# A change to a kernel

A Trainium2 kernel in Tile for eight cores. Each change is traced through the code before it is run; then its result is given, and at the end why.

## The inputs

From the reference program:

~~~python
D_MODEL = 1024
BATCH = 1
SEQ = 2048
DEPTH = 1
CTX_LEN = 256
GRID_W = 64
ROPE_THETA = 10000.0
Q_BLOCK = 128
LN_EPS = 1e-5
RMS_EPS = 1e-6
SUBLN_EPS = 1e-5
MLA_HEADS = 8
MLA_NOPE = 64
MLA_ROPE = 32
MLA_V = 64
MLA_Q_LORA = 384
MLA_KV_LORA = 256
MLA_WIDTH = MLA_HEADS * MLA_V
MLA_SCALE = (MLA_NOPE + MLA_ROPE) ** -0.5
DIFF_HEADS = 4
DIFF_HD = 64
DIFF_WIDTH = DIFF_HEADS * 2 * DIFF_HD
DIFF_SCALE = DIFF_HD ** -0.5
IN_SPLITS = (
    MLA_Q_LORA,
    MLA_KV_LORA,
    MLA_ROPE,
    MLA_WIDTH,
    DIFF_WIDTH,
    DIFF_WIDTH,
    DIFF_WIDTH,
    DIFF_WIDTH,
    2 * D_MODEL,
)
N_IN = sum(IN_SPLITS)
IN_OFFSETS = tuple(int(o) for o in np.cumsum(IN_SPLITS)[:-1])
ALPHA = (2 * DEPTH) ** 0.25
BETA = (8 * DEPTH) ** -0.25
kernel_name = "hybrid_mla_diffattn_dit_layer"
_drawn_inputs = setup_float32
def setup_float32(seed: int = 0) -> dict:
    key = jax.random.key(0)
    ks = jax.random.split(key, 20)
    nrm = lambda k, shape, s: jax.random.normal(k, shape, jnp.float32) * s
    L, D = DEPTH, D_MODEL
    return {
        "x": nrm(ks[0], (BATCH, SEQ, D), 1.0),
        "c": nrm(ks[1], (BATCH, D), 1.0),
        "ctx": nrm(ks[2], (BATCH, CTX_LEN, D), 1.0),
        "c_ctx": nrm(ks[3], (D,), 1.0),
        "w_mod": nrm(ks[4], (L, D, 3 * D), 0.5 * D ** -0.5),
        "b_mod": nrm(ks[5], (L, 3 * D), 0.01),
        "w_in": nrm(ks[6], (L, D, N_IN), D ** -0.5),
        "mla_q_norm": 1.0 + nrm(ks[7], (L, MLA_Q_LORA), 0.01),
        "mla_kv_norm": 1.0 + nrm(ks[8], (L, MLA_KV_LORA), 0.01),
        "w_uq": nrm(ks[9], (L, MLA_Q_LORA, MLA_HEADS * (MLA_NOPE + MLA_ROPE)), MLA_Q_LORA ** -0.5),
        "w_ukv": nrm(ks[10], (L, MLA_KV_LORA, MLA_HEADS * (MLA_NOPE + MLA_V)), MLA_KV_LORA ** -0.5),
        "diff_lambda": nrm(ks[11], (L, 4, DIFF_HD), 0.1),
        "diff_subln": 1.0 + nrm(ks[12], (L, 2 * DIFF_HD), 0.01),
        "w_oa": nrm(ks[13], (L, MLA_WIDTH, D), BETA * MLA_WIDTH ** -0.5),
        "w_ob": nrm(ks[14], (L, DIFF_WIDTH, D), BETA * DIFF_WIDTH ** -0.5),
        "w_out": nrm(ks[15], (L, D, D), BETA * D ** -0.5),
        "ln_g": 1.0 + nrm(ks[16], (L, D), 0.01),
        "ln_b": nrm(ks[17], (L, D), 0.01),
    }
def setup_float32(seed=0):
    import zlib
    import numpy as np
    out = dict(_drawn_inputs(seed))
    spreads = {}
    factors = {'ctx': 8.0,
     'c_ctx': 8.0,
     'b_mod': 8.0,
     'mla_q_norm': 8.0,
     'mla_kv_norm': 8.0,
     'w_uq': 8.0,
     'w_ukv': 6.794,
     'diff_lambda': 8.0,
     'diff_subln': 64.0,
     'w_oa': 6.748,
     'ln_g': 31.871,
     'ln_b': 32.84,
     'w_ob': 3.148}
    for name, (base, spread) in spreads.items():
        noise = np.random.default_rng([zlib.crc32(name.encode()), seed]).standard_normal(out[name].shape)
        drawn = base * np.exp(spread * noise) if base else spread * noise
        out[name] = __import__('jax').numpy.asarray(drawn.astype(out[name].dtype))
    for name, factor in factors.items():
        out[name] = (out[name] * factor).astype(out[name].dtype)
    return out
def setup_inputs():
    return {k: jnp.asarray(v).astype(jnp.bfloat16) for k, v in setup_float32(0).items()}
~~~

## The kernel

This version passes the check below. Parts that the changes do not touch are left out, as marked.

~~~python
import numpy as np
from contextlib import ExitStack
from concourse import mybir
import concourse.bass as bass
from concourse.kernels.custom_comms.mesh import tile_mesh_allgather_device, tile_mesh_alltoall_device
F32 = mybir.dt.float32
R32 = mybir.dt.float32r
BF = mybir.dt.bfloat16
ACT = mybir.ActivationFunctionType
ALU = mybir.AluOpType
AX = mybir.AxisListType
ALL = ("core_a", "core_b", "hbm")
GROUPS = [list(range(8))]
MLA_SCALE = 96.0 ** -0.5
DIFF_SCALE = 64.0 ** -0.5
ALPHA = 2.0 ** 0.25
def input_shard_spec():
    return {
        "x": (None, ALL, None),
        "w_mod": (None, None, ALL),
        "b_mod": (None, ALL),
    }
def _rope_rows(d_dim, half, tok):
    inv = 10000.0 ** (-np.arange(half, dtype=np.float64) / half)
    pos = [tok // 64, tok % 64]
    ang = np.zeros((d_dim, len(tok)))
    for d in range(d_dim):
        ang[d] = pos[d // (2 * half)] * inv[d % half]
    return np.cos(ang), np.sin(ang)
def _rope_perm(d_dim, half):
    p = np.zeros((d_dim, d_dim))
    for d in range(d_dim):
        if d % (2 * half) < half:
            p[d + half, d] = -1.0
        else:
            p[d - half, d] = 1.0
    return p
def kernel(tc, ins, outs):
    import ml_dtypes
# ... lines 40 to 43 left out
    for r in range(8):
# ... lines 45 to 47 left out
        td.append(np.tile(np.stack([cd, sd], 1)[:, :, None, :], (2, 1, 2, 1)))
        tq.append(np.tile(np.stack([cq_, sq_], 1), (4, 1, 1)))
# ... lines 50 to 55 left out
    cst_d = nc.inline_tensor(cst.astype(bf16), name="cst_d")
    w_in = ins["w_in"][0].rearrange("(k p) n -> p k n", p=128)
    E = mybir.EngineType
    with ExitStack() as st:
        per = st.enter_context(tc.sbuf_pool(name="per", bufs=1, side="left"))
        wgp = st.enter_context(tc.sbuf_pool(name="wgp", bufs=4, side="left"))
        wk = st.enter_context(tc.sbuf_pool(name="wk", bufs=2, side="left"))
        PE_ = tc.sbuf_pool(name="pe", bufs=1, side="right")
        pe = PE_.__enter__()
        WS = tc.sbuf_pool(name="wsm", bufs=3, side="right")
        wsm = WS.__enter__()
        PA = tc.sbuf_pool(name="pa", bufs=1, side="right")
        pa_ = PA.__enter__()
        PG = tc.psum_pool(name="psg0", bufs=8)
        psg0 = PG.__enter__()
        gen_pool = [psg0]
        MS = tc.manual_schedule(engines={E.PE, E.DVE, E.Activation, E.Pool, E.SP})
        MS.__enter__()
        pid = nc.sync.partition_id()
        pid_pe = nc.tensor.partition_id()
        pid_act = nc.scalar.partition_id()
        def gen(shape, dtype=F32, name="g"):
            return gen_pool[0].tile(shape, dtype, name=name, tag="g")
        def wtile(n, name="wg"):
            return wgp.tile([128, 8, n], BF, name=name, tag="wg")
        def stile(shape, name):
            return wsm.tile(shape, BF, name=name, tag="ws")
        def hold(t, src):
            nc.vector.tensor_copy(t, src)
        cin = per.tile([128, 2, 8], BF, name="cin")
        nc.sync.dma_start(out=cin[:, 0, :], in_=ins["c"][0].rearrange("(p k) -> p k", k=8))
        nc.sync.dma_start(out=cin[:, 1, :], in_=ins["c_ctx"].rearrange("(p k) -> p k", k=8))
        bm = per.tile([1, 384], BF, name="bm")
        nc.sync.dma_start(out=bm[:], in_=ins["b_mod"][0:1, :])
        wm = stile([128, 8, 384], "wm")
        nc.sync.dma_start(out=wm[:], in_=ins["w_mod"][0].rearrange("(p k) n -> p k n", k=8))
        xo = per.tile([128, 2, 1024], BF, name="xo")
        nc.sync.dma_start(out=xo[:], in_=ins["x"][0].rearrange("(i p) d -> p i d", p=128))
        cstb = per.tile([128, 3, 128], BF, name="cstb")
        nc.sync.dma_start(out=cstb[:], in_=cst_d[:, :, :])
        idb, prd = cstb[:, 0, :], cstb[:, 1, :]
        co = pa_.tile([128, 2, 1024], BF, name="co")
        nc.sync.dma_start(out=co[:], in_=ins["ctx"][0].rearrange("(i p) d -> p i d", p=128))
        QTd = per.tile([128, 2048], BF, name="QTd")
        KTd = per.tile([128, 2304], BF, name="KTd")
        Vd = per.tile([128, 18, 129], BF, name="Vd")
        QT = per.tile([97, 2048], R32, name="QT")
        KT = per.tile([97, 2304], R32, name="KT")
        Vm = per.tile([128, 18, 65], BF, name="Vm")
        onf = pe.tile([128, 768], F32, name="onf")
        nc.gpsimd.memset(onf[:], 1.0)
        one4 = per.tile([1, 2, 2], BF, name="one4")
        nc.vector.memset(one4[:], 0.0)
        nc.vector.memset(one4[:, :, 0:1], 1.0)
        onesb = per.tile([128, 128], BF, name="onesb")
        nc.vector.memset(onesb[:], 1.0)
        nc.vector.memset(Vd[:, 0:2, 128:129], 1.0)
        nc.vector.memset(Vm[:, 0:2, 64:65], 1.0)
        nc.vector.memset(QTd[64:128, :], 0.0)
        nc.vector.memset(KTd[64:128, :], 1.0)
        ones = pe.tile([128, 2], R32, name="ones")
        nc.vector.tensor_copy(ones[:], onf[:, 0:2])
        th = per.tile([128, 2, 8], F32, name="th")
        nc.scalar.activation(th[:], cin[:], ACT.Tanh, scale=0.5)
        s2 = per.tile([128, 2, 8], F32, name="s2")
        nc.vector.scalar_tensor_tensor(s2[:], th[:], 1.0, cin[:], op0=ALU.add, op1=ALU.mult)
        nc.vector.tensor_scalar(s2[:], s2[:], 0.5, None, op0=ALU.mult)
        sc = per.tile([128, 8, 2, 2], BF, name="sc")
        nc.vector.tensor_copy(sc[:, :, :, 0], s2[:].rearrange("p v k -> p k v"))
        nc.vector.tensor_tensor(sc[:, :, :, 1], s2[:].rearrange("p v k -> p k v"), sc[:, :, :, 0], op=ALU.subtract)
        for j in range(3):
            nc.vector.tensor_copy(KT[96:97, j * 768:(j + 1) * 768], onf[96:97, :])
        pm = gen([128, 3, 2, 2])
        for j in range(3):
# ... lines 130 to 132 left out
        m6 = per.tile([128, 3, 2], F32, name="m6")
        nc.vector.tensor_reduce(m6[:], pm[:], axis=AX.X, op=ALU.add)
        mod8 = per.tile([128, 8, 6], F32, name="mod8")
        tile_mesh_allgather_device(tc, mod8[:], m6[:].rearrange("p j v -> p (j v)"), "R p f -> S p R f", replica_groups=GROUPS)
        src = m6[0:1, 0, 0:1]
        qnb = pe.tile([128, 5], BF, name="qnb")
        wc1 = stile([128, 8, 288], "wc1")
        wc2 = stile([128, 8, 384], "wc2")
        tabd = pe.tile([128, 2, 2, 256], BF, name="tabd")
        tabq = pe.tile([128, 2, 256], F32, name="tabq")
# ... lines 143 to 156 left out
        idf = per.tile([128, 128], F32, name="idf")
        nc.vector.tensor_copy(idf[:], idb)
        prq = pe.tile([128, 128], R32, name="prq")
        nc.vector.tensor_copy(prq[:], cstb[:, 2, :])
        xT = pa_.tile([128, 2, 8, 128], BF, name="xT")
        cT = pa_.tile([128, 2, 8, 128], BF, name="cT")
# ... lines 163 to 172 left out
        mod = per.tile([128, 24, 2], F32, name="mod")
        nc.vector.tensor_copy(mod[:].rearrange("p b v -> p (b v)"), mod8[:].rearrange("p r s -> p (r s)"))
        nc.vector.tensor_scalar(mod[:, 8:16, :], mod[:, 8:16, :], 1.0, None, op0=ALU.add)
        wcR = pa_.tile([128, 8, 672], R32, name="wcR")
        hr = pa_.tile([128, 8, 512], R32, name="hr")
        hball = per.tile([128, 8, 512], BF, name="hball")
# ... lines 179 to 185 left out
        craw = pa_.tile([128, 2, 512], F32, name="craw")
# ... lines 187 to 193 left out
        for t in range(2):
            csq = wk.tile([128, 512], R32, name="csq", tag="w1")
# ... lines 196 to 198 left out
        kraw = pa_.tile([128, 256], R32, name="kraw")
# ... lines 200 to 204 left out
        qn = pe.tile([128, 5], F32, name="qn")
        nc.vector.tensor_copy(qn[:], qnb[:])
        cqR = pe.tile([128, 3, 256], R32, name="cqR")
        csqq = []
        for t in range(3):
# ... lines 210 to 212 left out
            csq = wk.tile([128, 256], R32, name="csq", tag=("w2", "w2", "w3")[t])
# ... lines 214 to 224 left out
        ka = pa_.tile([128, 256], F32, name="ka")
        kb = pa_.tile([128, 256], F32, name="kb")
        krs = pe.tile([128, 256], R32, name="krs")
        def rsqrt(dst, src, n, eps, t):
            I32 = mybir.dt.int32
            x = src
            if n is not None:
                nc.vector.tensor_scalar(t[1], src, 1.0 / n, eps, op0=ALU.mult, op1=ALU.add)
                x = t[1]
            nc.vector.tensor_scalar(dst.bitcast(I32), x.bitcast(I32), 1, None, op0=ALU.logical_shift_right)
            nc.vector.tensor_scalar(dst.bitcast(I32), dst.bitcast(I32), -1, 0x5F3759DF, op0=ALU.mult, op1=ALU.add)
            for _ in range(3):
                nc.vector.scalar_tensor_tensor(t[0], dst, -0.5, x, op0=ALU.mult, op1=ALU.mult)
                nc.vector.tensor_tensor(t[0], t[0], dst, op=ALU.mult)
                nc.vector.scalar_tensor_tensor(dst, t[0], 1.5, dst, op0=ALU.add, op1=ALU.mult)
        sK = pe.tile([64, 8, 256], BF, name="sK")
        sQ = pe.tile([64, 8, 256], BF, name="sQ")
        sV = pe.tile([128, 8, 2, 129], BF, name="sV")
        sMV = pe.tile([128, 8, 2, 65], BF, name="sMV")
        nc.gpsimd.memset(sV[:, :, :, 128:129], 1.0)
        nc.gpsimd.memset(sMV[:, :, :, 64:65], 1.0)
        def qk_mm(w, jj):
            pq_ = gen([128, 2, 256])
            for b in range(2):
                j = 2 * jj + b
                for k in range(8):
                    nc.tensor.matmul(pq_[:, b, :], w[:, k, j * 128:(j + 1) * 128], hball[:, k, 256:512], start=(k == 0), stop=(k == 7))
            qk = wk.tile([128, 2, 256], BF, name="qk", tag="w1")
            nc.scalar.copy(qk[:], pq_[:])
            t1 = wk.tile([128, 2, 256], BF, name="t1", tag="w2")
            nc.vector.tensor_tensor(t1[:], qk[:], tabd[:, 0], op=ALU.mult)
            return qk, t1, jj
        def qk_rope(st_, dst):
            qk, t1, jj = st_
            pr = gen([128, 2, 256])
            nc.tensor.matmul(pr[:], prd, qk[:], start=True, stop=True)
            t2 = wk.tile([128, 2, 256], BF, name="t2", tag="w3")
            nc.vector.tensor_tensor(t2[:], pr[:], tabd[:, 1], op=ALU.mult)
            for o in range(2):
                nc.vector.tensor_tensor(dst[:, 4 * jj + o:4 * jj + o + 3:2, :], t1[64 * o:64 * o + 64], t2[64 * o:64 * o + 64], op=ALU.add)
# ... lines 265 to 268 left out
        rc6 = pe.tile([128, 3, 6], F32, name="rc6")
# ... lines 270 to 275 left out
        for i in range(6):
            dg = pa_.tile([128, 128], F32, name=f"dgr{i}")
# ... lines 278 to 285 left out
        ckv = pe.tile([128, 2, 512], R32, name="ckv")
        for t in range(2):
            nc.vector.scalar_tensor_tensor(ckv[:, t, :], craw[:, t, :], qn[:, 3 + t:4 + t], rkv[:], op0=ALU.mult, op1=ALU.mult)
        rq = pe.tile([128, 256], F32, name="rq")
# ... lines 290 to 296 left out
        PS = tc.sbuf_pool(name="ps", bufs=1, side="right")
        ps_ = PS.__enter__()
        sMK = ps_.tile([64, 8, 256], R32, name="sMK")
        sMQ = ps_.tile([96, 8, 256], R32, name="sMQ")
        wcr = ps_.tile([128, 2, 128], R32, name="wcr")
        nc.scalar.copy(wcr[:], wukv[:, :, bass.ds(pid_act, 1), :].rearrange("p k o n -> p k (o n)"))
        wuqR = ps_.tile([128, 3, 768], R32, name="wuqR")
        wukvR = ps_.tile([128, 2, 1024], R32, name="wukvR")
# ... lines 305 to 309 left out
        for k in range(3):
            nc.gpsimd.tensor_copy(wuqR[:, k, 0:256].rearrange("p (h n) -> p h n", h=8), wuq[:, k, :, 64:96])
            nc.gpsimd.tensor_copy(wuqR[:, k, 256:768].rearrange("p (h n) -> p h n", h=8), wuq[:, k, :, 0:64])
        def v_mm(t):
            pv = gen([128, 4, 128])
            for k in range(8):
                nc.tensor.matmul(pv[:].rearrange("p a b -> p (a b)"), hball[:, k, 256 + t * 128:384 + t * 128], wdv[:, k, :], start=(k == 0), stop=(k == 7))
            nc.scalar.copy(sV[:, 0::2, t, 0:128], pv[:])
            nc.vector.tensor_copy(sV[:, 1::2, t, 0:128], pv[:])
        v_mm(0)
        qk_rope(b1, sQ)
        v_mm(1)
        def exchange(pairs):
            with tc.collective(replica_groups=GROUPS, shared_outs=[o for o, _ in pairs], sems=len(pairs)) as cc:
                for (o, i), sem in zip(pairs, cc.sems):
                    if len(i.shape) == 3:
                        cc.remote_dma_broadcast_einops(o, i, remote_sem=sem, rearrange="R p S f -> S p R f")
                    else:
                        cc.remote_dma_broadcast_einops(o, i, remote_sem=sem, repeat="R p f -> S p R f")
                for (o, _), sem in zip(pairs, cc.sems):
                    cc.wait_inc(sem, 16, acquire=[o])
# ... lines 331 to 333 left out
        for jj in range(2):
# ... lines 335 to 341 left out
        for t in range(2):
# ... lines 343 to 345 left out
            nc.scalar.copy(sMV[:, :, t, 0:64], pv[:])
        pr_ = gen([128, 2, 256])
        for b in range(2):
            for k in range(3):
                nc.tensor.matmul(pr_[:, b, :], wuqR[:, k, b * 128:(b + 1) * 128], cqR[:, k, :], start=(k == 0), stop=(k == 2))
        qraw = wk.tile([128, 2, 256], R32, name="qraw", tag="w1")
        nc.scalar.copy(qraw[:], pr_[:])
        rqt = ps_.tile([128, 2, 2, 256], F32, name="rqt")
# ... lines 354 to 356 left out
        ta = wk.tile([128, 2, 256], F32, name="ta", tag="w2")
        nc.vector.tensor_tensor(ta[:], qraw[:], rqt[:, 0], op=ALU.mult)
        pns = []
        for jj in range(2):
            pn = gen([128, 2, 256])
            for b in range(2):
                j = 2 * jj + b
                for k in range(3):
                    nc.tensor.matmul(pn[:, b, :], wuqR[:, k, 256 + j * 128:384 + j * 128], cqR[:, k, :], start=(k == 0), stop=(k == 2))
            pns.append(pn)
        prt = gen([128, 2, 256])
        nc.tensor.matmul(prt[:], prq[:], qraw[:], start=True, stop=True)
        for jj in range(2):
            for b in range(2):
                for o in range(2):
                    nc.vector.tensor_tensor(sMQ[0:64, 2 * (2 * jj + b) + o, :], pns[jj][64 * o:64 * o + 64, b, :], rq[64 * o:64 * o + 64], op=ALU.mult)
        tb = wk.tile([128, 2, 256], F32, name="tb", tag="w3")
        nc.vector.tensor_tensor(tb[:], prt[:], rqt[:, 1], op=ALU.mult)
        for hh in range(4):
            nc.vector.tensor_tensor(sMQ[64:96, hh:hh + 5:4, :], ta[32 * hh:32 * hh + 32], tb[32 * hh:32 * hh + 32], op=ALU.add)
        exchange([(KT[64:96, 256:2304].rearrange("d (r i) -> d r i", r=8), krs[64:96]),
                  (KT[0:64, 256:2304].rearrange("d (r i) -> d r i", r=8), sMK[:]),
                  (Vm[:, 2:18, :].rearrange("p (r t) d -> p r (t d)", r=8), sMV[:].rearrange("p h t d -> p h (t d)")),
                  (QT[0:96, :].rearrange("d (r i) -> d r i", r=8), sMQ[:])])
        pkc = gen([64, 256])
        for k in range(8):
            nc.tensor.matmul(pkc[:], wdk[:, k, bass.ds(pid_pe * 64, 64)], hball[:, k, 0:256], start=(k == 0), stop=(k == 7))
        nc.scalar.copy(KTd[0:64, 0:256], pkc[:])
        pv = gen([128, 2, 128])
        for i in range(2):
            for k in range(8):
                nc.tensor.matmul(pv[:, i, :], hball[:, k, i * 128:(i + 1) * 128], wdv[:, k, bass.ds((pid_pe // 2) * 128, 128)], start=(k == 0), stop=(k == 7))
        nc.scalar.copy(Vd[:, 0:2, 0:128], pv[:])
        pkn = gen([128, 256])
        for k in range(2):
            nc.tensor.matmul(pkn[:], wcr[:, k, :], ckv[:, k, 0:256], start=(k == 0), stop=(k == 1))
        nc.scalar.copy(KT[0:64, 0:256], pkn[0:64, :])
        pvm = gen([128, 2, 64])
        for i in range(2):
            for k in range(2):
                nc.tensor.matmul(pvm[:, i, :], ckv[:, k, i * 128:(i + 1) * 128], wcr[:, k, 64:128], start=(k == 0), stop=(k == 1))
        nc.scalar.copy(Vm[:, 0:2, 0:64], pvm[:])
        MS.__exit__(None, None, None)
        wgs = {}
        def gate_load(b):
            base = (672, 2720, 3232, 3744, 4256, 4768)[b]
            wgs[b] = wtile(512)
            hold(wgs[b][0:1, 0, 0:1], sV[0:1, 7, 1, 0:1] if b == 0 else wgs[b - 1][0:1, 7, 511:512])
            nc.sync.dma_start(out=wgs[b][:], in_=w_in[:, :, base:base + 512])
        gate_load(0)
        PS.__exit__(None, None, None)
        WS.__exit__(None, None, None)
        PE_.__exit__(None, None, None)
        PG.__exit__(None, None, None)
        p2 = st.enter_context(tc.sbuf_pool(name="p2", bufs=1, side="left"))
        pp = st.enter_context(tc.sbuf_pool(name="pp", bufs=3, side="left"))
        pst = st.enter_context(tc.psum_pool(name="pst", bufs=2))
        psa = st.enter_context(tc.psum_pool(name="psa", bufs=2))
        psg = st.enter_context(tc.psum_pool(name="psg", bufs=2))
        gen_pool[0] = psg
        gT = p2.tile([128, 8, 256], BF, name="gT")
        thT = p2.tile([128, 16, 256], BF, name="thT")
        def gate_unit(b, jj):
            pg = gen([128, 2, 256])
            for i in range(2):
                j = 2 * jj + i
                for k in range(8):
                    nc.tensor.matmul(pg[:, i, :], wgs[b][:, k, j * 128:(j + 1) * 128], hball[:, k, 256:512], start=(k == 0), stop=(k == 7))
            j0 = b * 4 + 2 * jj
            if b < 2:
                tg = wk.tile([128, 2, 256], F32, name="tg", tag="w2")
                nc.scalar.activation(tg[:], pg[:], ACT.Tanh, scale=0.5)
                nc.vector.scalar_tensor_tensor(gT[:, j0:j0 + 2, :], tg[:], 1.0, pg[:], op0=ALU.add, op1=ALU.mult)
            else:
                nc.scalar.activation(thT[:, j0 - 8:j0 - 6, :], pg[:], ACT.Tanh, scale=0.5)
        for b in range(1, 6):
            gate_load(b)
        fo = st.enter_context(tc.sbuf_pool(name="fo", bufs=1, side="right"))
        woab = fo.tile([128, 8, 1024], BF, name="woab")
        wout = fo.tile([128, 8, 1024], BF, name="wout")
        nc.sync.dma_start(out=woab[:, 4:8, :], in_=ins["w_ob"][0].rearrange("(k p) n -> p k n", p=128))
        nc.sync.dma_start(out=woab[:, 0:4, :], in_=ins["w_oa"][0].rearrange("(k p) n -> p k n", p=128))
        nc.sync.dma_start(out=wout[:], in_=ins["w_out"][0].rearrange("(k p) n -> p k n", p=128))
        sub = per.tile([128, 1], F32, name="sub")
        subb = per.tile([128, 1], BF, name="subb")
        nc.sync.dma_start(out=subb[:], in_=ins["diff_subln"][0].rearrange("(p o) -> p o", o=1))
        lng = fo.tile([128, 1024], BF, name="lng")
        lnb = fo.tile([128, 1024], BF, name="lnb")
        nc.sync.dma_start(out=lng[:], in_=ins["ln_g"][0].partition_broadcast(128))
        nc.sync.dma_start(out=lnb[:], in_=ins["ln_b"][0].partition_broadcast(128))
        dl = fo.tile([128, 4, 64], BF, name="dl")
        nc.sync.dma_start(out=dl[:].rearrange("p a b -> p (a b)"), in_=ins["diff_lambda"][0].rearrange("a b -> (a b)").partition_broadcast(128))
        nlam = per.tile([128, 1], F32, name="nlam")
        gbc = fo.tile([128, 1024], BF, name="gbc")
        def prep_lam():
            nc.vector.tensor_scalar(sub[:], subb[:], 0.5 * (1.0 - (0.8 - 0.6)), None, op0=ALU.mult)
            lp = fo.tile([128, 2, 64], F32, name="lp")
            nc.vector.tensor_tensor(lp[:], dl[:, 0::2, :], dl[:, 1::2, :], op=ALU.mult)
            ls = fo.tile([128, 2], F32, name="ls")
            nc.vector.tensor_reduce(ls[:], lp[:], axis=AX.X, op=ALU.add)
            le = fo.tile([128, 2], F32, name="le")
            nc.scalar.activation(le[:], ls[:], ACT.Exp)
            nc.vector.tensor_tensor(nlam[:], le[:, 1:2], le[:, 0:1], op=ALU.subtract)
            nc.vector.tensor_scalar(nlam[:], nlam[:], -(0.8 - 0.6), None, op0=ALU.add)
        def prep_wob(k):
            nc.vector.tensor_scalar(woab[:, 4 + k, :], woab[:, 4 + k, :], sub[:], None, op0=ALU.mult)
        def prep_gate(h):
            pgb = gen([128, 4, 128])
            for j in range(4):
                dg = wk.tile([128, 128], BF, name="dg")
                nc.vector.tensor_scalar(dg[:], idb, mod[:, 16 + h * 4 + j, 0:1], 0.5, op0=ALU.mult, op1=ALU.mult)
                nc.tensor.matmul(pgb[:, j, :], onesb[:], dg[:], start=True, stop=True)
            nc.vector.tensor_copy(gbc[:, h * 512:(h + 1) * 512], pgb[:].rearrange("p a b -> p (a b)"))
        def prep_wout(k):
            nc.vector.tensor_tensor(wout[:, k, :], wout[:, k, :], gbc[:], op=ALU.mult)
        def chunk(Q, rows, c):
            return Q[0:rows, :].rearrange("d (r p i) -> d p r i", r=8, p=2)[:, c // 2, 4 * (c % 2):4 * (c % 2) + 4, :]
        HD = dict(Q=QTd, K=KTd, mr=64, sr=128, V=Vd, dv=128, scale=DIFF_SCALE)
        HM = dict(Q=QT, K=KT, mr=96, sr=97, V=Vm, dv=64, scale=MLA_SCALE)
        nmt = {}
        def max_unit(H, c, qt):
            key = (H["dv"], c)
            if key not in nmt:
                nmt[key] = wk.tile([128, 4], F32, name="nm")
            nm = nmt[key]
            mx = wk.tile([128, 5], F32, name="mx")
            q0 = (4 * (c % 2) + qt) * 256 + (c // 2) * 128
            for g in range(5):
                n = 512 if g < 4 else 256
                pm_ = gen([128, 512])
                nc.tensor.matmul(pm_[:, 0:n], H["Q"][0:H["mr"], q0:q0 + 128], H["K"][0:H["mr"], g * 512:g * 512 + n], start=True, stop=True)
                nc.vector.tensor_reduce(mx[:, g:g + 1], pm_[:, 0:n], axis=AX.X, op=ALU.max)
            nc.vector.tensor_reduce(nm[:, qt:qt + 1], mx[:], axis=AX.X, op=ALU.max, negate=True)
        def max_end(H, c):
            nm = nmt[(H["dv"], c)]
            ptm = gen([1, 4, 128])
            for qt in range(4):
                nc.tensor.transpose(ptm[:, qt, :], nm[:, qt:qt + 1], idf[:])
            r = H["mr"]
            nc.vector.tensor_copy(chunk(H["Q"], r + 1, c)[r:r + 1], ptm[:])
        oD = [p2.tile([128, 8, 128], BF, name=f"oD{p}") for p in range(2)]
        oM = [p2.tile([128, 8, 64], BF, name=f"oM{p}") for p in range(2)]
        rD = [p2.tile([128, 8, 128], BF, name=f"rD{p}") for p in range(2)]
        rM = [p2.tile([128, 8, 64], BF, name=f"rM{p}") for p in range(2)]
        fs = {}
        def norm_d(p):
            od = fo.tile([128, 4, 128], F32, name="od")
            nc.vector.scalar_tensor_tensor(od[:], rD[p][:, 1::2, :], nlam[:], rD[p][:, 0::2, :], op0=ALU.mult, op1=ALU.add)
            sq = fo.tile([128, 4, 128], F32, name="sq")
            nc.vector.tensor_tensor(sq[:], od[:], od[:], op=ALU.mult)
            ms = fo.tile([128, 4], F32, name="ms")
            nc.vector.tensor_reduce(ms[:], sq[:], axis=AX.X, op=ALU.add)
            mt = fo.tile([128, 3, 4], F32, name="mt")
            rsqrt(mt[:, 2], ms[:], 128.0, 1e-5, (mt[:, 0], mt[:, 1]))
            odn = fo.tile([128, 4, 128], BF, name=f"odn{p}")
            for h in range(4):
                nc.vector.tensor_scalar(odn[:, h, :], od[:, h, :], mt[:, 2, h:h + 1], None, op0=ALU.mult)
            fs["odn", p] = odn
        def trans(p, m):
            if m == 0:
                fs["oT", p] = fo.tile([128, 8, 128], BF, name=f"oT{p}")
            oT = fs["oT", p]
            ptt = gen([128, 4, 128], BF)
            lo = 4 - 4 * m
            for t in range(4):
                src = fs["odn", p][:, t, :] if m == 0 else rM[p][:, 2 * t:2 * t + 2, :].rearrange("p a b -> p (a b)")
                nc.tensor.transpose(ptt[:, t, :], src, idb)
            nc.vector.tensor_tensor(oT[:, lo:lo + 4, :], ptt[:], gT[:, lo:lo + 4, p * 128:(p + 1) * 128], op=ALU.mult)
        def branch(p, m, h):
            if (m, h) == (0, 0):
                fs["ub", p] = fo.tile([128, 8, 128], BF, name=f"ub{p}")
                fs["uT", p] = fo.tile([128, 8, 128], BF, name=f"uT{p}")
            oT, ub, uT = fs["oT", p], fs["ub", p], fs["uT", p]
            lo = 4 - 4 * m
            pa = gen([128, 4, 128])
            for j in range(4):
                dc = (h * 4 + j) * 128
                for k in range(4):
                    nc.tensor.matmul(pa[:, j, :], woab[:, lo + k, dc:dc + 128], oT[:, lo + k, :], start=(k == 0), stop=(k == 3))
            hs = slice(h * 4, h * 4 + 4)
            if m == 0:
                nc.vector.scalar_tensor_tensor(ub[:, hs, :], thT[:, 8 + h * 4:12 + h * 4, p * 128:(p + 1) * 128], 1.0, pa[:], op0=ALU.add, op1=ALU.mult)
            else:
                ua = fo.tile([128, 4, 128], BF, name="ua")
                nc.vector.scalar_tensor_tensor(ua[:], thT[:, hs, p * 128:(p + 1) * 128], 1.0, pa[:], op0=ALU.add, op1=ALU.mult)
                nc.vector.tensor_tensor(uT[:, hs, :], ua[:], ub[:, hs, :], op=ALU.add)
        og = fo.tile([128, 8, 1024], BF, name="og")
        def zhalf(p, h):
            if h == 0:
                fs["z"] = fo.tile([128, 1024], F32, name="z")
                fs["zs"] = fo.tile([128, 12], F32, name="zs")
            z, zs, uT = fs["z"], fs["zs"], fs["uT", p]
            zq = fo.tile([128, 512], BF, name="zq")
            pz = gen([128, 512])
            for j in range(8):
                nc.tensor.matmul(pz[:], uT[:, j, :], wout[:, j, h * 512:(h + 1) * 512], start=(j == 0), stop=(j == 7))
            nc.vector.scalar_tensor_tensor(z[:, h * 512:(h + 1) * 512], xo[:, p, h * 512:(h + 1) * 512], ALPHA, pz[:], op0=ALU.mult, op1=ALU.add, accum_out=zs[:, h:h + 1])
            nc.scalar.activation(zq[:], z[:, h * 512:(h + 1) * 512], ACT.Square, accum_out=zs[:, 2 + h:3 + h])
        def lnorm(p):
            z, zs = fs["z"], fs["zs"]
            nc.vector.tensor_tensor(zs[:, 4:5], zs[:, 0:1], zs[:, 1:2], op=ALU.add)
            nc.vector.tensor_scalar(zs[:, 4:5], zs[:, 4:5], 1.0 / 1024, None, op0=ALU.mult)
            nc.vector.tensor_tensor(zs[:, 5:6], zs[:, 2:3], zs[:, 3:4], op=ALU.add)
            nc.vector.tensor_tensor(zs[:, 6:7], zs[:, 4:5], zs[:, 4:5], op=ALU.mult)
            nc.vector.scalar_tensor_tensor(zs[:, 7:8], zs[:, 5:6], 1.0 / 1024, zs[:, 6:7], op0=ALU.mult, op1=ALU.subtract)
            rsqrt(zs[:, 8:9], zs[:, 7:8], 1.0, 1e-5, (zs[:, 9:10], zs[:, 10:11]))
            zn = fo.tile([128, 1024], BF, name="zn")
            nc.vector.tensor_scalar(zn[:], z[:], zs[:, 4:5], zs[:, 8:9], op0=ALU.subtract, op1=ALU.mult)
            nc.vector.tensor_tensor(zn[:], zn[:], lng[:], op=ALU.mult)
            nc.vector.tensor_tensor(zn[:], zn[:], lnb[:], op=ALU.add)
            tile_mesh_allgather_device(tc, og[:], zn[:], "R p f -> S p R f", replica_groups=GROUPS)
            nc.sync.dma_start(out=out[0].rearrange("(r a i) d -> a i r d", r=8, a=2)[p], in_=og[:])
        chunks = [(HD, c) for c in range(4)] + [(HM, c) for c in range(4)]
        U = lambda f, *a: (lambda: f(*a))
        fill = [[] for _ in range(8)]
        for n in range(8):
            if n < 7:
                H, c = chunks[n + 1]
                fill[n] += [U(max_unit, H, c, qt) for qt in range(4)] + [U(max_end, H, c)]
        for i, (b, jj) in enumerate([(b, jj) for b in range(1, 6) for jj in range(2)]):
            fill[(0, 0, 1, 1, 2, 2, 3, 3, 4, 4)[i]].append(U(gate_unit, b, jj))
        fill[2] += [prep_lam] + [U(prep_wob, k) for k in range(4)]
        fill[4] += [U(norm_d, 0), U(prep_gate, 0), U(prep_gate, 1)] + [U(prep_wout, k) for k in range(8)]
        fill[5] += [U(norm_d, 1)]
        fill[5] += [U(trans, p, 0) for p in range(2)] + [U(branch, p, 0, h) for p in range(2) for h in range(2)]
        fill[7] += [U(trans, 0, 1), U(branch, 0, 1, 0), U(branch, 0, 1, 1), U(zhalf, 0, 0), U(zhalf, 0, 1), U(lnorm, 0)]
        groups = [(n, g) for n in range(8) for g in range(9)]
        pts = {}
        pos = {}
        def s_group(i):
            n, g = groups[i]
            H, c = chunks[n]
            ps = pst.tile([128, 2, 4, 128], F32, name="ps")
            for j in range(2):
                kt = 2 * g + j
                nc.tensor.matmul(ps[:, j], H["K"][0:H["sr"], kt * 128:(kt + 1) * 128], chunk(H["Q"], H["sr"], c), start=True, stop=True)
            pts[i] = pp.tile([128, 2, 4, 128], BF, name="pt")
            nc.scalar.activation(pts[i][:], ps[:], ACT.Exp, scale=H["scale"])
        def pv_group(i):
            n, g = groups[i]
            H, c = chunks[n]
            dv = H["dv"]
            per_bank = 4 if dv == 64 else 2
            if g == 0:
                pos[n] = [psa.tile([128, per_bank, dv + 1], F32, name="po") for _ in range(4 // per_bank)]
            pt = pts.pop(i)
            for j in range(2):
                kt = 2 * g + j
                for qt in range(4):
                    nc.tensor.matmul(pos[n][qt // per_bank][:, qt % per_bank, :], pt[:, j, qt, :], H["V"][:, kt, :],
                                     start=(kt == 0 and qt % per_bank == 0), stop=(kt == 17), skip_group_check=True)
            if g < 8:
                return
            rc = wk.tile([128, 4], F32, name="rc")
            for bk in range(4 // per_bank):
                nc.vector.reciprocal(rc[:, bk * per_bank:(bk + 1) * per_bank], pos[n][bk][:, :, dv])
            for qt in range(4):
                po = pos[n][qt // per_bank][:, qt % per_bank, 0:dv]
                r = 4 * (c % 2) + qt
                if dv == 128:
                    nc.vector.tensor_scalar(oD[c // 2][:, r, :], po, rc[:, qt:qt + 1], None, op0=ALU.mult)
                else:
                    nc.vector.tensor_scalar(oM[c // 2][:, r, :], po, rc[:, qt:qt + 1], 0.5, op0=ALU.mult, op1=ALU.mult)
            if c % 2 == 1:
                o, r = (oD, rD) if dv == 128 else (oM, rM)
                tile_mesh_alltoall_device(tc, r[c // 2][:], o[c // 2][:], replica_groups=GROUPS)
        gate_unit(0, 0)
        for qt in range(4):
            max_unit(HD, 0, qt)
        max_end(HD, 0)
        gate_unit(0, 1)
        s_group(0)
        for i, (n, g) in enumerate(groups):
            if i + 1 < len(groups):
                s_group(i + 1)
            u = fill[n]
            for f in u[len(u) * g // 8:len(u) * (g + 1) // 8]:
                f()
            pv_group(i)
        trans(1, 1)
        for h in range(2):
            branch(1, 1, h)
        for h in range(2):
            zhalf(1, h)
        lnorm(1)
~~~

## The check

Each version is built for the chip and then run in the instruction-level simulator with its race detector on. The run must end, and the outputs must be finite and agree with the reference within bounds. A version can fail by a data race, a semaphore race, a deadlock, NaN or inf, wrong values, a read of memory that it has not written, or a refusal by the build. The simulator fills memory that was never written with NaN and refuses most reads of bytes that still belong to an earlier tile. Tile gives a tile its slot at its first write; tiles of one tag take their slots in the order in which the code first writes them, while other ready work may be reordered; a deadlock over slots is found when the kernel is built. The race detector takes semaphore waits and drains, with what follows from them, as order. Queue order serves between TensorE's matmuls and transposes, except in the row-tile case below; on another engine it does not order a compute instruction's write after an earlier compute instruction's read, whatever the distance. It also counts as data races, when nothing orders them, two engines on one PSUM bank and 32-partition quadrant, reads included; two matmuls from different row tiles of one tiling mode into one bank and quadrant; and two Pool instructions in which different Q7 cores both read or both write the same 16 partitions, the cores being counted from each operand's start partition. A wait on an engine's compute instruction covers its earlier compute instructions. Most reads of SBUF or PSUM bytes last written under another tensor's name are refused, padding included.

## Change 1, to the kernel above

~~~diff
--- before.py
+++ after.py
@@ -69,8 +69,7 @@
         PG = tc.psum_pool(name="psg0", bufs=8)
         psg0 = PG.__enter__()
         gen_pool = [psg0]
-        MS = tc.manual_schedule(engines={E.PE, E.DVE, E.Activation, E.Pool, E.SP})
-        MS.__enter__()
+        st.enter_context(tc.manual_schedule(engines={E.PE, E.DVE, E.Activation, E.Pool, E.SP}))
         pid = nc.sync.partition_id()
         pid_pe = nc.tensor.partition_id()
         pid_act = nc.scalar.partition_id()
@@ -396,13 +395,15 @@
             for k in range(2):
                 nc.tensor.matmul(pvm[:, i, :], ckv[:, k, i * 128:(i + 1) * 128], wcr[:, k, 64:128], start=(k == 0), stop=(k == 1))
         nc.scalar.copy(Vm[:, 0:2, 0:64], pvm[:])
-        MS.__exit__(None, None, None)
         wgs = {}
+        scr = per.tile([1, 16], BF, name="scr")
+        def after(i, src):
+            nc.sync.dma_start(out=scr[0:1, i:i + 1], in_=src)
         def gate_load(b):
             base = (672, 2720, 3232, 3744, 4256, 4768)[b]
             wgs[b] = wtile(512)
-            hold(wgs[b][0:1, 0, 0:1], sV[0:1, 7, 1, 0:1] if b == 0 else wgs[b - 1][0:1, 7, 511:512])
             nc.sync.dma_start(out=wgs[b][:], in_=w_in[:, :, base:base + 512])
+        after(0, sV[0:1, 7, 1, 0:1])
         gate_load(0)
         PS.__exit__(None, None, None)
         WS.__exit__(None, None, None)
@@ -429,14 +430,24 @@
                 nc.vector.scalar_tensor_tensor(gT[:, j0:j0 + 2, :], tg[:], 1.0, pg[:], op0=ALU.add, op1=ALU.mult)
             else:
                 nc.scalar.activation(thT[:, j0 - 8:j0 - 6, :], pg[:], ACT.Tanh, scale=0.5)
-        for b in range(1, 6):
-            gate_load(b)
         fo = st.enter_context(tc.sbuf_pool(name="fo", bufs=1, side="right"))
         woab = fo.tile([128, 8, 1024], BF, name="woab")
         wout = fo.tile([128, 8, 1024], BF, name="wout")
+        for b in range(1, 4):
+            after(b, wgs[b - 1][0:1, 7, 511:512])
+            gate_load(b)
+        after(4, wgs[3][0:1, 7, 511:512])
         nc.sync.dma_start(out=woab[:, 4:8, :], in_=ins["w_ob"][0].rearrange("(k p) n -> p k n", p=128))
+        after(5, woab[0:1, 7, 1023:1024])
+        gate_load(4)
+        after(6, wgs[4][0:1, 7, 511:512])
         nc.sync.dma_start(out=woab[:, 0:4, :], in_=ins["w_oa"][0].rearrange("(k p) n -> p k n", p=128))
-        nc.sync.dma_start(out=wout[:], in_=ins["w_out"][0].rearrange("(k p) n -> p k n", p=128))
+        after(7, woab[0:1, 3, 1023:1024])
+        gate_load(5)
+        after(8, wgs[5][0:1, 7, 511:512])
+        for i in range(2):
+            nc.sync.dma_start(out=wout[:, 4 * i:4 * i + 4, :], in_=ins["w_out"][0].rearrange("(k p) n -> p k n", p=128)[:, 4 * i:4 * i + 4, :])
+            after(9 + i, wout[0:1, 4 * i + 3, 1023:1024])
         sub = per.tile([128, 1], F32, name="sub")
         subb = per.tile([128, 1], BF, name="subb")
         nc.sync.dma_start(out=subb[:], in_=ins["diff_subln"][0].rearrange("(p o) -> p o", o=1))
@@ -471,15 +482,13 @@
             nc.vector.tensor_tensor(wout[:, k, :], wout[:, k, :], gbc[:], op=ALU.mult)
         def chunk(Q, rows, c):
             return Q[0:rows, :].rearrange("d (r p i) -> d p r i", r=8, p=2)[:, c // 2, 4 * (c % 2):4 * (c % 2) + 4, :]
-        HD = dict(Q=QTd, K=KTd, mr=64, sr=128, V=Vd, dv=128, scale=DIFF_SCALE)
-        HM = dict(Q=QT, K=KT, mr=96, sr=97, V=Vm, dv=64, scale=MLA_SCALE)
-        nmt = {}
-        def max_unit(H, c, qt):
-            key = (H["dv"], c)
-            if key not in nmt:
-                nmt[key] = wk.tile([128, 4], F32, name="nm")
-            nm = nmt[key]
-            mx = wk.tile([128, 5], F32, name="mx")
+        HD = dict(i=0, Q=QTd, K=KTd, mr=64, sr=128, V=Vd, dv=128, scale=DIFF_SCALE)
+        HM = dict(i=1, Q=QT, K=KT, mr=96, sr=97, V=Vm, dv=64, scale=MLA_SCALE)
+        nmax = p2.tile([128, 2, 4, 4], F32, name="nmax")
+        xmax = p2.tile([128, 5], F32, name="xmax")
+        rcp = p2.tile([128, 4], F32, name="rcp")
+        def max_full(H, c, qt):
+            nm, mx = nmax[:, H["i"], c], xmax
             q0 = (4 * (c % 2) + qt) * 256 + (c // 2) * 128
             for g in range(5):
                 n = 512 if g < 4 else 256
@@ -487,8 +496,14 @@
                 nc.tensor.matmul(pm_[:, 0:n], H["Q"][0:H["mr"], q0:q0 + 128], H["K"][0:H["mr"], g * 512:g * 512 + n], start=True, stop=True)
                 nc.vector.tensor_reduce(mx[:, g:g + 1], pm_[:, 0:n], axis=AX.X, op=ALU.max)
             nc.vector.tensor_reduce(nm[:, qt:qt + 1], mx[:], axis=AX.X, op=ALU.max, negate=True)
+        def max_ctx(H, c, u):
+            pm_ = gen([128, 2, 256])
+            for i in range(2):
+                q0 = (4 * (c % 2) + 2 * u + i) * 256 + (c // 2) * 128
+                nc.tensor.matmul(pm_[:, i, :], H["Q"][0:H["mr"], q0:q0 + 128], H["K"][0:H["mr"], 0:256], start=True, stop=True)
+            nc.vector.tensor_reduce(nmax[:, H["i"], c, 2 * u:2 * u + 2], pm_[:], axis=AX.X, op=ALU.max, negate=True)
         def max_end(H, c):
-            nm = nmt[(H["dv"], c)]
+            nm = nmax[:, H["i"], c]
             ptm = gen([1, 4, 128])
             for qt in range(4):
                 nc.tensor.transpose(ptm[:, qt, :], nm[:, qt:qt + 1], idf[:])
@@ -567,72 +582,127 @@
             tile_mesh_allgather_device(tc, og[:], zn[:], "R p f -> S p R f", replica_groups=GROUPS)
             nc.sync.dma_start(out=out[0].rearrange("(r a i) d -> a i r d", r=8, a=2)[p], in_=og[:])
         chunks = [(HD, c) for c in range(4)] + [(HM, c) for c in range(4)]
-        U = lambda f, *a: (lambda: f(*a))
-        fill = [[] for _ in range(8)]
-        for n in range(8):
-            if n < 7:
-                H, c = chunks[n + 1]
-                fill[n] += [U(max_unit, H, c, qt) for qt in range(4)] + [U(max_end, H, c)]
-        for i, (b, jj) in enumerate([(b, jj) for b in range(1, 6) for jj in range(2)]):
-            fill[(0, 0, 1, 1, 2, 2, 3, 3, 4, 4)[i]].append(U(gate_unit, b, jj))
-        fill[2] += [prep_lam] + [U(prep_wob, k) for k in range(4)]
-        fill[4] += [U(norm_d, 0), U(prep_gate, 0), U(prep_gate, 1)] + [U(prep_wout, k) for k in range(8)]
-        fill[5] += [U(norm_d, 1)]
-        fill[5] += [U(trans, p, 0) for p in range(2)] + [U(branch, p, 0, h) for p in range(2) for h in range(2)]
-        fill[7] += [U(trans, 0, 1), U(branch, 0, 1, 0), U(branch, 0, 1, 1), U(zhalf, 0, 0), U(zhalf, 0, 1), U(lnorm, 0)]
+        ptr = p2.tile([128, 2, 2, 128], BF, name="ptr")
+        okf = p2.tile([128, 8, 4], BF, name="okf")
         groups = [(n, g) for n in range(8) for g in range(9)]
         pts = {}
         pos = {}
-        def s_group(i):
-            n, g = groups[i]
-            H, c = chunks[n]
+        def scores(H, c, g):
             ps = pst.tile([128, 2, 4, 128], F32, name="ps")
             for j in range(2):
                 kt = 2 * g + j
                 nc.tensor.matmul(ps[:, j], H["K"][0:H["sr"], kt * 128:(kt + 1) * 128], chunk(H["Q"], H["sr"], c), start=True, stop=True)
-            pts[i] = pp.tile([128, 2, 4, 128], BF, name="pt")
-            nc.scalar.activation(pts[i][:], ps[:], ACT.Exp, scale=H["scale"])
+            pt = pp.tile([128, 2, 4, 128], BF, name="pt")
+            nc.scalar.activation(pt[:], ps[:], ACT.Exp, scale=H["scale"])
+            return pt
+        def accumulate(H, po, pt, g):
+            per_bank = 4 // len(po)
+            for j in range(2):
+                kt = 2 * g + j
+                for qt in range(4):
+                    nc.tensor.matmul(po[qt // per_bank][:, qt % per_bank, :], pt[:, j, qt, :], H["V"][:, kt, :],
+                                     start=(kt == 0 and qt % per_bank == 0), stop=(kt == 17), skip_group_check=True)
+        def finish(H, c, po, qts=range(4), rc=None):
+            dv, per_bank = H["dv"], len(qts) // len(po)
+            rc = wk.tile([128, 4], F32, name="rc") if rc is None else rc
+            for bk in range(len(po)):
+                nc.vector.reciprocal(rc[:, bk * per_bank:(bk + 1) * per_bank], po[bk][:, :, dv])
+            for i, qt in enumerate(qts):
+                o = po[i // per_bank][:, i % per_bank, 0:dv]
+                r = 4 * (c % 2) + qt
+                if dv == 128:
+                    nc.vector.tensor_scalar(oD[c // 2][:, r, :], o, rc[:, i:i + 1], None, op0=ALU.mult)
+                else:
+                    nc.vector.tensor_scalar(oM[c // 2][:, r, :], o, rc[:, i:i + 1], 0.5, op0=ALU.mult, op1=ALU.mult)
+        def s_group(i):
+            n, g = groups[i]
+            H, c = chunks[n]
+            pts[i] = scores(H, c, g)
         def pv_group(i):
             n, g = groups[i]
             H, c = chunks[n]
-            dv = H["dv"]
-            per_bank = 4 if dv == 64 else 2
             if g == 0:
-                pos[n] = [psa.tile([128, per_bank, dv + 1], F32, name="po") for _ in range(4 // per_bank)]
-            pt = pts.pop(i)
-            for j in range(2):
-                kt = 2 * g + j
-                for qt in range(4):
-                    nc.tensor.matmul(pos[n][qt // per_bank][:, qt % per_bank, :], pt[:, j, qt, :], H["V"][:, kt, :],
-                                     start=(kt == 0 and qt % per_bank == 0), stop=(kt == 17), skip_group_check=True)
-            if g < 8:
-                return
-            rc = wk.tile([128, 4], F32, name="rc")
-            for bk in range(4 // per_bank):
-                nc.vector.reciprocal(rc[:, bk * per_bank:(bk + 1) * per_bank], pos[n][bk][:, :, dv])
-            for qt in range(4):
-                po = pos[n][qt // per_bank][:, qt % per_bank, 0:dv]
-                r = 4 * (c % 2) + qt
-                if dv == 128:
-                    nc.vector.tensor_scalar(oD[c // 2][:, r, :], po, rc[:, qt:qt + 1], None, op0=ALU.mult)
-                else:
-                    nc.vector.tensor_scalar(oM[c // 2][:, r, :], po, rc[:, qt:qt + 1], 0.5, op0=ALU.mult, op1=ALU.mult)
-            if c % 2 == 1:
-                o, r = (oD, rD) if dv == 128 else (oM, rM)
-                tile_mesh_alltoall_device(tc, r[c // 2][:], o[c // 2][:], replica_groups=GROUPS)
+                nb = 1 if H["dv"] == 64 else 2
+                pos[n] = [psa.tile([128, 4 // nb, H["dv"] + 1], F32, name="po") for _ in range(nb)]
+            po = pos[n]
+            accumulate(H, po, pts.pop(i), g)
+            if g == 8:
+                finish(H, c, po)
+                if n < 7:
+                    per_bank = 4 // len(po)
+                    for bk in range(len(po)):
+                        nc.vector.tensor_scalar(okf[:, n, bk * per_bank:(bk + 1) * per_bank], po[bk][:, :, H["dv"]], 1e30, None, op0=ALU.is_lt)
+        flg = {}
+        def flag(lo, hi):
+            w = (hi - lo) * 4
+            pf = gen([1, w])
+            nc.tensor.matmul(pf[:], onesb[:, 0:1], okf[:, lo:hi, :].rearrange("p a b -> p (a b)"), start=True, stop=True)
+            fs_ = p2.tile([1, 2], F32, name=f"fs{lo}")
+            nc.vector.tensor_reduce(fs_[:, 0:1], pf[:], axis=AX.X, op=ALU.add)
+            fi = p2.tile([1, 1], mybir.dt.int32, name=f"fi{lo}")
+            nc.vector.tensor_scalar(fi[:], fs_[:, 0:1], 128.0 * w - 0.5, None, op0=ALU.is_lt)
+            flg[lo] = fi
+        def redo(lo, hi):
+            v = nc.values_load(flg[lo][0:1, 0:1], min_val=0, max_val=1)
+            with tc.If(v > 0):
+                for n in range(lo, hi):
+                    H, c = chunks[n]
+                    for qt in range(4):
+                        max_full(H, c, qt)
+                    max_end(H, c)
+                    for hq in range(2):
+                        po = gen([128, 2, H["dv"] + 1])
+                        for g in range(9):
+                            ps = gen([128, 2, 2, 128])
+                            for j in range(2):
+                                kt = 2 * g + j
+                                nc.tensor.matmul(ps[:, j], H["K"][0:H["sr"], kt * 128:(kt + 1) * 128], chunk(H["Q"], H["sr"], c)[:, 2 * hq:2 * hq + 2, :], start=True, stop=True)
+                            nc.scalar.activation(ptr[:], ps[:], ACT.Exp, scale=H["scale"])
+                            for j in range(2):
+                                for i in range(2):
+                                    nc.tensor.matmul(po[:, i, :], ptr[:, j, i, :], H["V"][:, 2 * g + j, :],
+                                                     start=(g + j + i == 0), stop=(g == 8 and j == 1), skip_group_check=True)
+                        finish(H, c, [po], (2 * hq, 2 * hq + 1), rcp)
+        def send(o, r):
+            tile_mesh_alltoall_device(tc, r[:], o[:], replica_groups=GROUPS)
+        U = lambda f, *a: (lambda: f(*a))
+        fill = [[[] for _ in range(9)] for _ in range(8)]
+        def put(n, gs, units):
+            for i, u in enumerate(units):
+                fill[n][gs[len(gs) * i // len(units)]].append(u)
+        for n in range(7):
+            H, c = chunks[n + 1]
+            if n < 6:
+                put(n, [4, 6, 7], [U(max_ctx, H, c, 0), U(max_ctx, H, c, 1), U(max_end, H, c)])
+            else:
+                put(n, [1, 3, 5, 6, 7], [U(max_full, H, c, qt) for qt in range(4)] + [U(max_end, H, c)])
+        put(4, [2], [U(flag, 0, 4)])
+        put(4, [5], [U(redo, 0, 4), U(send, oD[0], rD[0]), U(send, oD[1], rD[1])])
+        put(6, [2], [U(flag, 4, 6)])
+        put(6, [4], [U(redo, 4, 6), U(send, oM[0], rM[0])])
+        put(7, [2], [U(flag, 6, 7)])
+        put(7, [4], [U(redo, 6, 7)])
+        for i, (b, jj) in enumerate([(b, jj) for b in range(1, 6) for jj in range(2)]):
+            put((0, 0, 1, 1, 2, 2, 3, 3, 4, 4)[i], [(1, 5)[i % 2]], [U(gate_unit, b, jj)])
+        put(2, [1, 2, 3, 4, 5], [prep_lam] + [U(prep_wob, k) for k in range(4)])
+        put(5, [0, 1, 2, 3, 4, 5, 6], [U(prep_gate, 0), U(prep_gate, 1)] + [U(prep_wout, k) for k in range(8)])
+        put(4, [8], [U(norm_d, 0)])
+        put(5, [1], [U(norm_d, 1)])
+        put(5, [0, 1, 2, 3, 5, 8], [U(trans, 0, 0), U(branch, 0, 0, 0), U(branch, 0, 0, 1), U(trans, 1, 0), U(branch, 1, 0, 0), U(branch, 1, 0, 1)])
+        put(7, [0, 1, 2, 3, 5, 6], [U(trans, 0, 1), U(branch, 0, 1, 0), U(branch, 0, 1, 1), U(zhalf, 0, 0), U(zhalf, 0, 1), U(lnorm, 0)])
         gate_unit(0, 0)
-        for qt in range(4):
-            max_unit(HD, 0, qt)
+        max_ctx(HD, 0, 0)
+        max_ctx(HD, 0, 1)
         max_end(HD, 0)
         gate_unit(0, 1)
         s_group(0)
         for i, (n, g) in enumerate(groups):
             if i + 1 < len(groups):
                 s_group(i + 1)
-            u = fill[n]
-            for f in u[len(u) * g // 8:len(u) * (g + 1) // 8]:
+            for f in fill[n][g]:
                 f()
             pv_group(i)
+        send(oM[1], rM[1])
         trans(1, 1)
         for h in range(2):
             branch(1, 1, h)
~~~

### Trace

1. The diff, in order.
   - The manual schedule over PE, DVE, Activation, Pool and SP now lasts until `st` closes.
   - `hold` before each gate load goes. `scr` (per, 32 B padded) and `after`, a 2-byte SP DMA, come in.
   - Weight loads on SP are re-ordered, and `wout` is split in two.
   - `nmax` and `xmax` (p2) replace the wk tags `nm` and `mx`; `rcp` (p2) is new. `max_unit` becomes `max_full`, and `max_ctx` is new.
   - `scores`, `accumulate`, `finish` are factored out; `okf`, `flag`, `redo`, `ptr` are new, with `tc.If`.
   - The all-to-alls become explicit `send` calls, and the fill list is placed per group.

2. SP order. Does `gate_load(4)` block SP for ever? Tag `wg` has four slots, so loads 0 to 3 fill them, and load 4 needs tile 0 free. Its readers are `gate_unit(0, 0)` and `gate_unit(0, 1)`, on PE before the main loop, and the DMA of `after(1, ...)`, earlier on SP. They need only load 0, `hball` and psg slots, nothing later on SP. Load 5 needs tile 1 free: `gate_unit(1, *)` sits at n=0, g=1 and g=5, and needs only load 1. The later SP loads (`dl`, `subb`) are first wanted at n=2. No cycle follows from the printed lines.

3. `after`. Columns 0 to 10 of `scr` are each written once and never read. Each source is written by an earlier DMA, or for `sV[0:1, 7, 1, 0:1]` by the `v_mm(1)` copy, under its own name. With `hold` gone, the load itself is the tile's first write, and every gate matmul reads after that load.

4. Space. Left: per about 48,544 B, wgp 32,768, wk 12,288 + 512 + 64 = 12,864, p2 24,576 + 1,472 new, pp 6,144: 126,368. Right, fo: 32,768 (woab, wout) + 4,096 (lng, lnb) + 512 (dl) + 2,048 (gbc) + 576 (lp, ls, le) + 4,096 (od, sq) + 96 + 2,048 (odn) + 12,288 (oT, ub, uT) + 16,384 (og) + 4,096 (z) + 64 + 1,024 (zq) + 2,048 (zn) + 1,024 (ua) = 83,168. Total 209,536 of about 212,800, so about 3,300 B remain. The passing code stood at about 208,160; the growth is 1,376 B. Tiles in left-out lines are not counted, but the printed lines give no overflow.

5. PSUM. pst holds 2 × 2 banks, psa 2, psg 2: eight. In `redo`, does `po` with a new `ps` exceed two psg slots? `ps` of g=0 takes one and `po` the other. `ps` of g=1 takes the first after the Exp frees it. The loop ends and `finish` frees `po`. It fits.

6. Accumulation. In `redo`, `start=(g + j + i == 0)` is true once, for the first matmul in the bank. Column block i=1 then finds clear bits and overwrites, as the Trainium skill's PSUM page describes for disjoint columns. In `max_ctx` two starts share a bank, but neither output accumulates; only bits are cleared, not data.

7. Fill timing. Is chunk n+1's max row ready when `s_group` of its g=0 is issued? That issue is at n, g=8, ahead of the fill. `max_end` is placed at g=7 for every n. Closed. `send(oD...)` is at n=4, g=5 and `norm_d(0)` at g=8. `norm_d(1)` is at n=5, g=1 and `trans(1, 0)` at g=3. `trans(0, 1)` is at n=7, g=0, after `send(oM[0], rM[0])` at n=6, g=4. The ten prep units fall at g 0,0,1,2,2,3,4,4,5,6 of n=5, before `zhalf` at n=7.

8. The flag. `okf[:, lo:hi, :]` is filled by the `finish` of chunks lo to hi-1: two halves for dv=128, one write of four for dv=64. For lo=0, hi=4, w=16, a full count is 2,048 against 2,047.5. For w=8 and w=4 the thresholds are 1,023.5 and 511.5. All groups are finished before the flag reads them. An infinite sum gives `is_lt` 0, so `redo` is taken, and its `finish` rewrites every row of that chunk before the send.

9. What does the subtracted number bound now? `max_ctx` takes only `H["K"][0:H["mr"], 0:256]`, the 256 context keys. `scores` then applies Exp to all 2,304 keys with that number in the extra row of Q. The original took the full row, so every exponent was near or below 0. Now a latent key may score above the context maximum, and the exponent is positive.

10. How large, with these inputs? For the differential heads nothing in `w_in` is scaled up; scores against the latent keys after `DIFF_SCALE` are of order one to a few, and the excess is far under 88. No overflow there, and `redo(0, 4)` is skipped.

11. For MLA: the query is an RMS-normed vector times `mla_q_norm` (8) times `w_uq` (8 × 384^-0.5), about 64 per component. The key's non-rotary part is `mla_kv_norm` (8) times `w_ukv` (6.794 × 256^-0.5), about 54. A dot over 64 components spreads by about 8 × 64 × 54 = 27,600; times 96^-0.5 that is about 2,800. The maximum of 2,304 such scores lies among the first 256 for about one query in nine. For the others the excess is usually hundreds to thousands.

12. First trip of chunk 4 (HM, c=0): `max_ctx` at n=3, `s_group` with `ACT.Exp, scale=H["scale"]` into bf16 `pt`. The float32 exponential overflows above about 88, so `pt` receives +inf for most queries at groups g ≥ 1. The Trainium skill says the tables short-circuit infinities and clamp out-of-range inputs, but not that exp saturates finite; its ScalarE page speaks of exp as one that "overflows far positive".

13. `accumulate` multiplies those infinities by V of both signs, so `po` takes ±inf and, where two infinities of opposite sign meet, NaN. The denominator column is +inf, its reciprocal 0, and `finish` writes 0 × inf = NaN into `oM[0]`. Chunks 5 and 6 do the same; chunk 7 uses `max_full` and does not.

14. Does `redo` close it? It repairs `oM` before `send`, so the outputs would come out finite and right. It runs only after non-finite values were written to `pt`, `po` and `oM`. The check counts NaN or inf as a failure, and the listed class includes values that turn up on the way. Nothing keeps these values from arising.

15. Weighing. Ordering, slots, banks, flag arithmetic and space all close on the printed lines. The one fault is certain on every schedule: Exp against a context-only maximum overflows in chunk 4 with these inputs. If only outputs were tested for finiteness, `redo` would save the run; that is the main doubt. The forecast is that inf, then NaN, is met on the way in chunk 4.

Verdict before the run: it produces NaN or inf (chance of passing: 39 in 100).

### Result

The version produced NaN or inf.

~~~text
concourse.bass_interp.WorkerFailure: Worker process crashed during simulation: 1 (exit code 1), 4 (exit code 1), 6 (exit code 1), 8 (exit code 1)
Worker 1 raised bass_rust.NonfiniteError: dt.float32@ps_1618_set:[[1024, 128], [1, 1024]]_acted has 412 nonfinite elements, 0.3143310546875%
(The other workers' errors are in this exception's `raised`, and on stderr.)
~~~

## Trying a fix

Step 12 found this fault. The message counts 412 of 131,072 elements of Worker 1's `ps` result, shape 128 by 1024, nonfinite after the `ACT.Exp` in `scores`. A repair must cap the exponent there, below overflow, while a capped row still fails the 1e30 test and reaches `redo`.

~~~diff
--- before.py
+++ after.py
@@ -594,4 +594,5 @@
                 nc.tensor.matmul(ps[:, j], H["K"][0:H["sr"], kt * 128:(kt + 1) * 128], chunk(H["Q"], H["sr"], c), start=True, stop=True)
             pt = pp.tile([128, 2, 4, 128], BF, name="pt")
+            nc.vector.tensor_scalar(ps[:], ps[:], 70.0 / H["scale"], None, op0=ALU.min)
             nc.scalar.activation(pt[:], ps[:], ACT.Exp, scale=H["scale"])
             return pt
~~~

Each exponent is at most 70, so each exponential is at most about 2.5e30. A sum of 2,304 stays near 5.8e33, leaving room for V, yet one capped score exceeds 1e30 and triggers `redo`, which uses the full maximum. No space is added. The new in-place PSUM write on VectorE follows queue order without a cycle. The main risk is the `tc.If` arm inside the manual schedule, whose execution the first fault hid. Chance of passing: 72 in 100.

The patched version passed the check.

The run confirms that the capped version passes; it was not run on a chip. The patch cures the overflow in `scores`, but adds a VectorE pass between matmul and Exp on every score tile, and chunks 4 to 6 still rest on `redo`. "Follows queue order" is loose: the matmul and the Exp run on other engines, so the waits on `ps` place the new write between them. "A repair must cap the exponent there" is too strong: `max_full` before those chunks would also serve. "Triggers `redo`" fails for chunk 7, outside `if n < 7:`, though its full maximum leaves the cap idle.

## Why change 1 failed

The rule that decides the case is that a nonfinite result of an activation, such as this `ACT.Exp`, stops the run even when it would later be overwritten; the message shows the stop, and the printed `redo` is the later overwrite. Before the change `max_unit` took the maximum over all 2,304 keys for every chunk, so no exponent lay far above 0.

On a chip only the checker objects (not run): each overflowed sum fails `is_lt` 1e30, `redo` rewrites chunks 4 to 6 with the full maximum, and each `send` follows its `redo`.

The trace in hindsight. The forecast was right and by the real cause. Steps 9, 11 and 12 decided it. One detail of step 8 is wrong, without effect on the verdict: `okf` is written in `pv_group` after its call of `finish`, not by `finish`, which writes only `rc` and the rows of `oD` or `oM`. The message names `ps` but no chunk, so that it was chunk 4 rests on the estimate of step 11. The result settles the doubt of steps 14 and 15: the simulator stops at the Exp result itself, before `redo` can act, so the NaN of step 13 was never reached. Step 10 stays an estimate, since the patched version caps the differential scores too.

To carry over. When a softmax maximum is taken over only part of the keys, work out from the input scales how far the other keys can exceed it. A later redo does not help under a check that stops at the first nonfinite activation result; a cap on the exponent does, if a capped row still sets off the redo.
